# A change to a kernel

A Trainium2 kernel in raw Bass. Each change is traced through the code before it is run; then its result is given, and at the end why.

## The inputs

From the reference program:

~~~python
D_MODEL = 1024
BATCH = 1
SEQ = 512
DEPTH = 2
N_HEADS = 16
HEAD_DIM = 64
A_HEADS = 8
B_HEADS = 8
MOBA_BLOCK = 256
MOBA_TOPK = 3
MOBA_Q_CHUNK = 64
IDX_HEADS = 16
IDX_DIM = 64
DSA_TOPK_MAX = 256
DSA_Q_CHUNK = 128
DILATED_PATTERNS = ((128, 1), (512, 4), (2048, 16))
REL_BUCKETS = 32
REL_MAX_DIST = 128
D_FF = 2816
CONV_WIDTH = 3
RMS_EPS = 1e-6
DEPTH_2 = 1
CTX_LEN = 256
GRID_W = 64
BRANCH_WIDTH = 512
N_BRANCH = 3
A_KV_HEADS = 2
WINDOW = 128
B_KV_HEADS = 2
C_HEADS = 4
C_DK = 128
C_DV = 128
CHUNK = 64
BLOCK = 128
CONV_W = 3
ROPE_THETA = 10000.0
AXIS_ROPE_DIM = HEAD_DIM // 2
N_MOD = 6
EPS = 1e-6
NEG_BIG = -1e30
PROJ_SIZES = (A_HEADS * HEAD_DIM, A_KV_HEADS * HEAD_DIM, A_KV_HEADS * HEAD_DIM,
              B_HEADS * HEAD_DIM, B_KV_HEADS * HEAD_DIM, B_KV_HEADS * HEAD_DIM,
              C_HEADS * C_DK, C_HEADS * C_DK, C_HEADS * C_DK, C_HEADS * C_DV, C_HEADS * C_DV,
              N_BRANCH * D_MODEL)
PROJ_WIDTH = sum(PROJ_SIZES)
def setup_inputs(seed=0):
    out = dict(first_inputs(seed))
    for name, value in second_inputs(seed + 1).items():
        if name != "x":
            out[name + "_2"] = value
    return out
def setup_inputs(seed=0):
    import zlib
    import numpy as np
    out = dict(_drawn_inputs(seed))
    spreads = {}
    factors = {'idx_k_norm': 4.696,
     'attn_norm': 2.96,
     'final_norm': 2.809,
     'ctx_2': 4.4,
     'b_mod_2': 2.826,
     'norm_mix_2': 7.284,
     'norm_ffn_2': 9.971,
     'sink_a_2': 8.0,
     'qn_b_2': 8.0,
     'kn_b_2': 8.0,
     'gn_c_2': 8.0,
     'b_dw_2': 23.633}
    for name, (base, spread) in spreads.items():
        noise = np.random.default_rng([zlib.crc32(name.encode()), seed]).standard_normal(out[name].shape)
        drawn = base * np.exp(spread * noise) if base else spread * noise
        out[name] = jnp.asarray(drawn.astype(out[name].dtype))
    for name, factor in factors.items():
        out[name] = (out[name] * factor).astype(out[name].dtype)
    return out
~~~

## The kernel

This version passes the check below. Parts that the changes do not touch are left out, as marked.

~~~python
import math
from contextlib import ExitStack
import numpy as np
import concourse.bass as bass
from concourse import mybir
F = mybir.dt.float32
R = mybir.dt.float32r
U8 = mybir.dt.uint8
ALU = mybir.AluOpType
ACT = mybir.ActivationFunctionType
AX = mybir.AxisListType
S = 512
D = 1024
KD = 8
DFF = 2816
HALF = 11
CTX = 256
EPS = 1e-6
BIG = 1e30
# ... lines 20 to 23 left out
N_SLOT = HALF * 128
SM = {}
# ... lines 26 to 32 left out
CN = {}
# ... lines 34 to 70 left out
class Queue:
    def __init__(self, sem):
        self.sem, self.n, self.items = sem, 0, []
    def put(self, fn, *waits, inc=1):
        self.items.append((flat(waits), fn, self.sem, inc))
        self.n += inc
        return (self.sem, self.n)
    def dma(self, fn, slot, *waits):
        slot[1] += 16
        self.items.append((flat(waits), fn, slot[0], 16))
        return (slot[0], slot[1])
    def run(self, eng):
        seen = {}
        for waits, fn, sem, inc in self.items:
# ... lines 85 to 89 left out
            if inc:
                ins.then_inc(sem, inc)
def flat(x):
    out = []
    for y in x:
        if y is None:
            continue
        if isinstance(y, list):
            out += flat(y)
        else:
            out.append(y)
    return out
# ... lines 102 to 105 left out
def build_in(nc, t, out, ctx, dbg, stop):
    def sem(name):
        return ctx.enter_context(nc.semaphore(name))
    PE, V, A, P, SP = (Queue(sem(f"s_{x}")) for x in ("pe", "dve", "act", "pool", "sp"))
    base0 = (nc.sbuf_base + 63) // 64 * 64
    top = [base0]
    def sb(name, shape, dt=F, at=None):
        n = int(np.prod(shape[1:])) * (1 if dt == U8 else 4)
        n = (n + 63) // 64 * 64
        if at is None:
            off = top[0]
            top[0] += n
        else:
            off = at
        assert off + n <= nc.sbuf_usable_end, (name, off + n)
        return nc.alloc_sbuf_tensor_at(name, list(shape), dt, offset=off)
    ps = [ctx.enter_context(nc.psum_tensor(f"ps{i}", [128, 1024], F)) for i in range(4)]
    bank = [ps[i // 2][:, (i % 2) * 512:(i % 2) * 512 + 512] for i in range(8)]
    free = [[] for _ in range(8)]
    def slot(name):
        return [sem(name), 0]
    XT = sb("XT", [128, KD, S])
    hH = sb("hH", [128, KD, S], R)
    hL = sb("hL", [128, KD, S], R)
    NR, NH = 3, 3
# ... lines 131 to 134 left out
    tails = [ring_at + i * N_SLOT * 4 + 4096 for i in range(NR + 2 * NH)]
# ... lines 136 to 139 left out
    sc1 = sb("sc1", [128, 64])
    mark0 = top[0]
    def C(name, a=0, b=None):
        lo, hi = CN[name]
        return cn[:, lo + a:(hi if b is None else lo + b)]
    def M(name, a=0, b=None):
        lo, hi = SM[name]
        return sm[:, lo + a:(hi if b is None else lo + b)]
    ident = C("ident")
    d_cn, d_sm, d_x, d_misc = slot("d_cn"), slot("d_sm"), slot("d_x"), slot("d_misc")
    t_sm = SP.dma(lambda e: e.dma_start(sm[:], t["smalls"]), d_sm)
    t_x = SP.dma(lambda e: e.dma_start(XT[:], t["xT"]), d_x)
    t_cn = SP.dma(lambda e: e.dma_start(cn[:], t["consts"]), d_cn)
# ... lines 153 to 161 left out
    def advance():
        while True:
            n = U["load"]
            if n < len(units) and (n < NR or (n - NR) in raw_free):
                kt, nc_ = size(n)
                name, i = units[n]
                dst = rawb[n % NR][:, :kt * nc_]
                src = t[name][i]
# ... lines 170 to 174 left out
            if n < U["load"] and n < U["take"] + 4:
                if U["hs"] < U["rel"] + NH:
                    k = U["hs"] % NH
                    kt, nc_ = size(n)
                    r, H, L = rawb[n % NR][:, :kt * nc_], wHb[k][:, :kt * nc_], wLb[k][:, :kt * nc_]
# ... lines 180 to 202 left out
    def mm(o, l, r, start, stop, *w, inc=0):
        return PE.put(lambda e: e.matmul(o, l, r, start=start, stop=stop), *w, inc=inc)
    def gemm_cols(name, i, parts, *w):
        n, H, L, tok = take(name, i)
        kt = size(n)[0]
        last = None
        for xH, xL, o, xt in parts:
            for k in range(kt):
                mm(o, H[:, k, :], xH(k), k == 0, False, tok, xt[k], *w)
                mm(o, H[:, k, :], xL(k), False, False)
                last = mm(o, L[:, k, :], xH(k), False, k == kt - 1, inc=int(k == kt - 1))
        release(n, last)
        return last
    def gemm_rows16(name, i, parts, *w):
        n, H, L, tok = take(name, i)
        last = None
        for xH, xL, o in parts:
            for k in range(KD):
                mm(o, xH(k), H[:, k, :], k == 0, False, tok, *w)
                mm(o, xH(k), L[:, k, :], False, False)
                last = mm(o, xL(k), H[:, k, :], False, k == KD - 1, inc=int(k == KD - 1))
        release(n, last)
        return last
    def copy(q, o, i, *w, scale=1.0):
        if q is A:
            return A.put(lambda e: e.activation(o, i, ACT.Copy, scale=scale), *w)
        if scale == 1.0:
            return q.put(lambda e: e.tensor_copy(o, i), *w)
        return q.put(lambda e: e.tensor_scalar(o, i, scale, None, ALU.mult), *w)
    def act(o, i, f, *w, **kw):
        return A.put(lambda e: e.activation(o, i, f, **kw), *w)
    def tt(q, o, a, b, op, *w):
        return q.put(lambda e: e.tensor_tensor(o, a, b, op), *w)
    def stt(o, a, s, b, op0, op1, *w):
        return V.put(lambda e: e.scalar_tensor_tensor(o, a, s, b, op0, op1), *w)
    def ts(q, o, a, s1, s2, op0, op1, *w):
        if s2 is None:
            return q.put(lambda e: e.tensor_scalar(o, a, s1, None, op0), *w)
        return q.put(lambda e: e.tensor_scalar(o, a, s1, s2, op0, op1), *w)
# ... lines 242 to 250 left out
    mn = sb("mn", [128, 16, 4])
    den = sb("den", [128, 16, 4])
# ... lines 253 to 257 left out
        return act(o, o, ACT.Exp, a, scale=-0.5), a
    def sumsq(x, n, ones, b, ready):
        a = act(sq[0][:, :n], x, ACT.Square, ready, sq_free[0])
        last = mm(bank[b][:, :n], ones, sq[0][:, :n], True, True, a, t_cn, free[b], inc=1)
# ... lines 262 to 273 left out
    def norm_scale(n, b=7):
        last = mm(bank[b][:, :n], C("ones"), ssum[:, :n], True, True, ss["tok"], t_cn, free[b], inc=1)
        ss["free"] = [last]
        r, a = rsqrt_of(rs[:, :n], bank[b][:, :n], D, last, rs_free[0])
        free[b] = [a]
        return r
    def norm_split(src, n, ready, gain, dH, dL, d_free, shift=None, gtok=None):
        r = norm_scale(n)
        toks = []
        for k in range(KD):
# ... lines 284 to 293 left out
            toks.append([c, d])
            rs_free[0] = [a]
        return toks
# ... lines 297 to 303 left out
    mm(bank[0][0:32, :], rel[:], oh[:, 0:512], True, True, ta, tb)
    a = mm(bank[1][0:32, 0:TOEP - 512], rel[:], oh[:, 512:TOEP], True, True, inc=1)
    a1 = tt(V, mrow[:, 0:512], bank[0][0:32, :], mrow[:, 0:512], ALU.add, a, tc)
    a2 = tt(V, mrow[:, 512:TOEP], bank[1][0:32, 0:TOEP - 512], mrow[:, 512:TOEP], ALU.add, a)
    free[0], free[1] = [a1], [a2]
    t_toep = SP.dma(lambda e: e.dma_start(t["toep"], mrow[:]), d_rel[3], a1, a2)
    advance()
    def toep_src(h):
        return bass.AP(t["toep"].tensor, h * TOEP, [[1, 128], [1, 512]])
    top[0] = mark1
    tm = [sb(f"tm{i}", [128, S]) for i in range(2)]
# ... lines 315 to 425 stand in the diff
        return x.rearrange("p (i n) -> p i n", n=128)[:, :, ::-1]
    def hk(z):
        return lambda k: z[:, k, :]
    xready = {k: [t_x] for k in range(KD)}
    h_done = [[]]
    for k in range(KD):
        add_square(XT[:, k, :], k, t_x)
    def add_x(m, b, tok, scale=None, w=None, square=True):
        if scale is None:
            a = tt(V, XT[:, m, :], bank[b], XT[:, m, :], ALU.add, tok, xready[m])
        else:
            a = stt(XT[:, m, :], bank[b], scale, XT[:, m, :], ALU.mult, ALU.add, tok, xready[m], w)
        free[b] = [a]
# ... lines 439 to 442 left out
    def pe_done():
        return (PE.sem, PE.n)
    dslots = {}
    def debug(name, ap, *w):
        if name in dbg:
            dslots[name] = slot("dbg_" + name)
            tk = SP.dma(lambda e: e.dma_start(dbg[name], ap), dslots[name], *w)
            SP.items.append(([tk], lambda e: None, None, 0))
            return tk
    def xdbg(name):
        tk = debug(name, XT[:], [xready[m] for m in range(8)])
# ... lines 454 to 462 left out
    def mod_unit():
# ... lines 464 to 469 left out
        W_, tok = mbuf[u % 4], m_tok.pop(u)
# ... lines 471 to 491 left out
    def mod_flush():
        flush_later()
        lo, hi = mod_state.get("from", 0), mod_state["n"]
# ... lines 495 to 503 left out
    top[0] = mark1
# ... lines 505 to 513 left out
    def ffn(layer, up, down, gain, taps, cw, cb, spare, start, shift=None, gtok=None, scale=None):
# ... lines 515 to 525 left out
        def conv(b, n, dst, tok, fr):
            off0, j0 = taps[0]
            assert off0 == 0
            a = act(dst, bank[b], ACT.Identity, tok, fr, t_sm, scale=M(cw, j0 * 44 + n, j0 * 44 + n + 1),
                    bias=M(cb, n, n + 1))
            for off, j in taps[1:]:
                w_ = M(cw, j * 44 + n, j * 44 + n + 1)
# ... lines 533 to 538 left out
        for half in range(2):
            g_tok = []
            for j in range(HALF):
# ... lines 542 to 549 left out
                s_ = act(sg[z][:], cg_[z][:], ACT.Silu, ag, ffn_free["sg"][z])
                ffn_free["cg"][z] = [s_]
                p_ = tt(P, sg[z][:], sg[z][:], cv[z][:], ALU.mult, s_, av)
# ... lines 553 to 556 left out
                g_tok.append([gh, gl])
                if spare:
                    while mod_state["loaded"] < min(end, mod_state["n"] + 4):
                        mod_load(mod_state["loaded"])
                    for _ in range(2 if j == 0 else 1):
                        mod_unit()
            h_done[0] = [pe_done()]
            for m in range(8):
                b = 4 + m % 3
                tk = gemm_cols(down, half * 8 + m, [(hk(gH), hk(gL), bank[b], g_tok)], free[b])
                add_x(m, b, tk, None if scale is None else scale(m), gtok, half == 1)
# ... lines 568 to 570 left out
        return [tk, ffn_free["sg"][0], ffn_free["sg"][1], [xready[m] for m in range(8)]]
    TAPS1 = ((0, 2), (1, 1), (2, 0))
    TAPS2 = ((0, 1), (1, 0), (-1, 2))
    def attn_load_bias(h, slot_i, row, need):
        return SP.dma(lambda e: e.dma_start(tm[slot_i][:], toep_src(row)), d_tm[slot_i], t_toep, need)
    top[0] = mark2
# ... lines 577 to 590 stand in the diff
                    gtok=t_sm)
    tk = gemm_cols("we", 0, [(hk(hH), hk(hL), bank[0], hw)], free[0])
    c0 = copy(V, kiT[:], bank[0], tk)
    free[0] = [c0]
    a = sumsq(kiT[:], S, C("blk"), 6, [c0])
    r, a = rsqrt_of(rs[:], bank[6], 64, a, rs_free[0])
    free[6] = [a]
    t_ki = stt(kiT[:], kiT[:], M("idxk"), rs[:], ALU.mult, ALU.mult, r, c0)
    rs_free[0] = [t_ki]
    tk = gemm_rows16("wi", 0, [(lambda k, i=i: hH[:, k, i * 128:i * 128 + 128], lambda k, i=i: hL[:, k, i * 128:i * 128 + 128],
                              bank[1][:, i * 16:i * 16 + 16]) for i in range(4)], hw, free[1])
    w64 = wiR[:].rearrange("p a b -> p (a b)")
    a = ts(V, w64, bank[1][:, 0:64], 0.25, None, ALU.mult, None, tk)
    free[1] = [a]
    tk = mm(bank[1][:, 0:64], C("anti"), w64, True, True, a, t_cn, free[1], inc=1)
    t_wi = copy(V, w64, bank[1][:, 0:64], tk)
    free[1] = [t_wi]
    t_qi = []
    for c in range(8):
        b = c % 4
        tk = gemm_cols("we", 1 + c, [(hk(hH), hk(hL), bank[b], hw)], free[b])
        a = copy((V, A)[c % 2], turned(qiT[:, c, :]), in_blocks(bank[b]), tk)
        free[b] = [a]
        t_qi.append(a)
# ... lines 615 to 617 left out
    for i in range(1, 4):
        W = 128 * (i + 1)
        prev = None
        for h in range(16):
            b, z = 4 + n % 3, n % 2
            p0 = 64 * (h % 2)
            tk = mm(bank[b][:, :W], qiT[p0:p0 + 64, h // 2, i * 128:i * 128 + 128], kiT[p0:p0 + 64, :W], True, True,
                    t_ki, t_qi[h // 2], free[b], inc=1)
            a = act(rl[z][:, :W], bank[b][:, :W], ACT.Relu, tk, sc_free[z], scale=0.125)
            free[b] = [a]
            w_ = wiR[:, i, h:h + 1]
            if h == 0:
                prev = ts(V, sco[i][:], rl[z][:, :W], w_, None, ALU.mult, None, a, t_wi)
            else:
                prev = stt(sco[i][:], rl[z][:, :W], w_, sco[i][:], ALU.mult, ALU.add, a, prev, t_wi)
            sc_free[z] = [prev]
# ... lines 634 to 640 stand in the diff
            src = sco[i]
            prev = t_sco[i]
            for r_ in range(KEEP // 8):
                a = V.put(lambda e, i=i: e.max(m8[:], sco[i][:]), prev)
                prev = V.put(lambda e, i=i: e.match_replace(sco[i][:], m8[:], sco[i][:], LOW), a)
                if r_ % 4 == 3:
                    yield None
            t_sco[i] = ts(V, sco[i][:], sco[i][:], -2e38, BIG, ALU.is_gt, ALU.mult, prev)
            yield None
    def v_unit(name, c, b, dst, key, *w):
        tk = gemm_cols(name, c, [(hk(hH), hk(hL), bank[b], hw)], free[b])
        j = c % 2
        a = copy(A, sq[j][:], bank[b], tk, sq_free[j])
        free[b] = [a]
        flush_later()
        def turn():
            z = 4 + j
            for i in range(4):
                x = PE.put(lambda e, o=bank[z][:, i * 128:i * 128 + 128], i_=sq[j][:, i * 128:i * 128 + 128]:
                           e.transpose(o, i_, ident), a, t_cn, free[z], inc=int(i == 3))
# ... lines 661 to 665 left out
    t_qk = {}
    for c in range(24):
# ... lines 668 to 670 left out
        if kind < 2:
            tk = gemm_cols("we", 9 + c, [(hk(hH), hk(hL), bank[b], hw)], free[b])
            flush_later()
            dst = (qT, kT)[kind][:, g * 4 + cc, :]
            a = copy(A, turned(dst) if kind == 0 else in_blocks(dst), in_blocks(bank[b]), tk,
                     scale=(-0.125, 1.0)[kind])
# ... lines 677 to 683 left out
    for _ in tki:
        pass
    h_done[0] = [pe_done()]
    def run_attn(heads, row0, masked):
        tmt = {}
        st = {"n": 0}
# ... lines 690 to 697 left out
        def qk(h, i):
            p0 = 64 * (h % 2)
            c = h // 2
            W = 128 * (i + 1)
            tok = [t_qk[(c // 4, 0, c % 4)], t_qk[(c // 4, 1, c % 4)]]
            return [(qT[p0:p0 + 64, c, i * 128:i * 128 + 128], kT[p0:p0 + 64, c, :W], 0, W, tok)]
        def bias(h, i):
            k, tok = tmt[h]
            bap = tm[k][:, 384 - 128 * i:512]
            if masked and i > 0:
                z = i % 2
                W = 128 * (i + 1)
                a = tt(P, bz[z][:, :W], bap, sco[i][:], ALU.add, tok, t_sco[i], bz_free[z])
                st["bz"] = (z, a)
                return bz[z][:, :W], [a]
            st["bz"] = None
            return bap, [tok]
        def fill(h, i, m):
            if st["bz"] is not None:
                bz_free[st["bz"][0]] = [m]
            if i == 3:
                k, _ = tmt[h]
                tm_free[k] = [m, st["bz"][1]] if st["bz"] else [m]
# ... lines 721 to 740 stand in the diff
            add_x(m, b, tk)
        h_done[0] = [tk]
        return tk
    tk = mix_out("wo0")
    start = [tk, t_mix]
    if stop > 1:
        fin = ffn(0, "up0", "dn0", att_gain("ffn0"), TAPS1, "cw0", "cb0", True, start)
    xdbg("x1")
    if stop > 2:
        hw = norm_split(lambda k: XT[:, k, :], S, lambda k: xready[k], att_gain("attn1"), hk(hH), hk(hL), h_done[0])
        for c in range(24):
            b = c % 4
            kind, cc = c // 8, c % 8
            if kind < 2:
                tk = gemm_cols("wq1", c, [(hk(hH), hk(hL), bank[b], hw)], free[b])
                dst = (qT, kT)[kind][:, cc, :]
                a = copy(A, turned(dst) if kind == 0 else in_blocks(dst), in_blocks(bank[b]), tk, fin,
                         scale=(-0.125, 1.0)[kind])
                free[b] = [a]
                t_qk[(cc // 4, kind, cc % 4)] = a
            else:
                v_unit("wq1", c, b, vR[:, :, cc * 128:cc * 128 + 128], (cc // 4, kind, cc % 4), fin)
# ... lines 763 to 779 stand in the diff
            a = stt(XT[:, k, :], XT[:, k, :], M("final", k, k + 1), rs[:], ALU.mult, ALU.mult, r, xready[k])
            xready[k] = [a]
            add_square(XT[:, k, :], k, a)
        rs_free[0] = [a]
        tmod = mod_state["tok"]
        gm = sc1[:, 8:16]
        gc = sc1[:, 16:24]
        gf = sc1[:, 24:32]
        g1 = stt(gm, modT[:, 8:16, 0], 1.0, M("mix2"), ALU.add, ALU.mult, tmod, t_sm)
        g2 = stt(gc, modT[:, 8:16, 1], 1.0, M("mix2"), ALU.add, ALU.mult, tmod, t_sm)
        g3 = stt(gf, modT[:, 32:40, 0], 1.0, M("ffn2"), ALU.add, ALU.mult, tmod, t_sm)
        qn8 = ts(V, sc1[:, 32:33], M("qn"), -0.125, None, ALU.mult, None, t_sm)
        nsk = ts(V, sc1[:, 40:48], M("sink"), -1.0, None, ALU.mult, None, t_sm)
        smalls2 = [g1, g2, g3, qn8, nsk]
        f0 = fence()
        join(f0, V, A, P, PE)
# ... lines 796 to 823 stand in the diff
            add_square(ctxT[:, k, :], k, t_ctx)
        hc = norm_split(lambda k: ctxT[:, k, :], CTX, lambda k: [t_ctx], lambda k: gc[:, k:k + 1], hk(hcH),
                        hk(hcL), None, shift=lambda k: modT[:, k, 1:2], gtok=smalls2)
        hboth = [hw, hc]
        hcl = [hc[k] for k in range(KD)]
        def both(b0, b1):
            return [(hk(hH), hk(hL), bank[b0], hw), (hk(hcH), hk(hcL), bank[b1][:, :CTX], hcl)]
        def b128(b, c):
            return bank[b][:, c * 128:c * 128 + 128]
        def b3(x, n):
            return x.rearrange("p (i d) -> p i d", i=n)
        def head_norm(x, n, gain, w, b=7):
            a = sumsq(x, n, C("blk"), b, w)
            r, a1 = rsqrt_of(rs[:, :n], bank[b][:, :n], 64, a, rs_free[0])
            free[b] = [a1]
            a = stt(x, x, gain, rs[:, :n], ALU.mult, ALU.mult, r, w)
            rs_free[0] = [a]
# ... lines 841 to 851 stand in the diff
        def rope(dst, x, w):
            b = 4 + rope_n[0] % 2
            j = rope_n[0] % 2
            rope_n[0] += 1
            a = mm(bank[b], C("rot"), x, True, True, w, t_cn, free[b], inc=1)
            u = tt(V, hf[j][:], bank[b], ropes[:, 1, :], ALU.mult, a, t_rope, hf_free[j])
            free[b] = [u]
            c = tt(P, dst, x, ropes[:, 0, :], ALU.mult, w, t_rope)
            d = tt(P, dst, dst, hf[j][:], ALU.add, c, u)
            hf_free[j] = [d]
            return a, d
        t_k2, t_v2, t_q2 = {}, {}, {}
        for g, (kT2, vR2, uk, uv) in enumerate(((akT, avR, 4, 5), (bkT, bvR, 10, 11))):
            tk = gemm_cols("win", uk, both(0, 1), free[0], free[1])
            a = copy(A, qtmp[g], bank[0], tk, qt_free[g])
            c = copy(A, kT2[:, S:], bank[1][:, :CTX], tk)
            free[0], free[1] = [a], [c]
            if g == 1:
                a = head_norm(qtmp[g], S, M("kn"), [a])
                c = head_norm(kT2[:, S:], CTX, M("kn"), [c])
            x1, x2 = rope(kT2[:, 0:S], qtmp[g], [a])
            qt_free[g] = [x1, x2]
            t_k2[g] = [x2, c]
            tk = gemm_cols("win", uv, both(2, 3), free[2], free[3])
# ... lines 876 to 882 stand in the diff
                tk = gemm_cols("win", (0, 6)[g] + c, [(hk(hH), hk(hL), bank[b], hw)], free[b])
                a = copy(A, qtmp[j], bank[b], tk, qt_free[j], scale=(-0.125, 1.0)[g])
                free[b] = [a]
                if g == 1:
                    a = head_norm(qtmp[j], S, sc1[:, 32:33], [a, qn8])
                x1, x2 = rope((aqT, bqT)[g][:, c, :], qtmp[j], [a])
# ... lines 889 to 895 stand in the diff
            g, h = h // 8, h % 8
            p0 = 64 * (h // 4)
            q = (aqT, bqT)[g][p0:p0 + 64, h % 4, i * 128:i * 128 + 128]
            k = (akT, bkT)[g][p0:p0 + 64, :]
            tok = [t_q2[(g, h % 4)], t_k2[g]]
            if g == 1:
                return [(q, k[:, 0:512], 0, 512, tok), (q, k[:, 512:768], 512, 256, tok)]
            lo, hi = local(i)
            out_ = [(q, k[:, 512:768], 0, 256, tok), (q, k[:, lo * 128:lo * 128 + 256], 256, 256, tok)]
            if hi - lo == 2:
                out_.append((q, k[:, hi * 128:hi * 128 + 128], 512, 128, tok))
            return out_
        def bias2(h, i):
            if h >= 8:
                return None
# ... lines 911 to 933 stand in the diff
        decR = sb("decR", [128, 2, 1024], R)
        uR = sb("uR", [128, 2, 128], R, at=tails[0])
        lmask = [sb(f"lmask{i}", [128, 8 - i, 128], U8, at=tails[1 + i]) for i in range(2)]
        zc = [sb(f"zc{i}", [128, 768]) for i in range(2)]
        vc = sb("vc", [128, 768])
# ... lines 939 to 942 left out
        vr = sb("vr", [128, 6, 128])
        qts = [sb(f"qt{i}", [128, S]) for i in range(2)]
        E4 = sb("E4", [128, 4, 4, 128])
        Z = [in_blocks(ssum[:, :]), in_blocks(hf[1][:, :])]
        scT = in_blocks(hf[0][:, :])
        qa = [in_blocks(sq[i][:, :]) for i in range(2)]
        st8 = [sb(f"st{i}", [128, 3, 128], at=tails[3 + i]) for i in range(3)]
        def state(d, c):
            n_ = 4 * d + c
            return st8[n_ // 3][:, n_ % 3, :]
        def mask(n_):
            return lmask[n_ // 8][:, n_ % 8:n_ % 8 + 1, :].to_broadcast([128, 4, 128])
# ... lines 955 to 967 left out
        z_tk, vc_tk, q_tk, s_tk = {}, {}, {}, {}
# ... lines 969 to 990 left out
        for _ in projections(0):
            pass
        lf_fr, kd_fr, kc_fr, vr_fr, qa_fr, st_fr, sc_fr2 = [], [], [[], []], [], [[], []], [[], []], []
        t6_fr, e_free, z_f = [], [t_lm], [[], []]
        sc_t = None
        for h in range(4):
            gen = projections(h + 1) if h < 3 else iter(())
            qt = in_blocks(qts[h % 2][:, :])
            v_t = None
            qa_t, st_t, kc_t = {}, {}, {}
            for d in range(2):
                zt = z_tk[(h, d)]
                x = act(t6[:], zc[d][:], ACT.Abs, zt, t6_fr)
                x = act(t6[:], t6[:], ACT.Exp, x, scale=-1.0)
                x = act(t6[:], t6[:], ACT.Ln, x, bias=1.0)
                lf_t = stt(lfc[:], zc[d][:], 0.0, t6[:], ALU.min, ALU.subtract, x, zt, lf_fr, kd_fr)
                x = tt(V, t6[:], lfc[:], zc[d][:], ALU.subtract, lf_t)
                z_fr[d] = [x]
                kc_t[d] = act(kcc[d][:], t6[:], ACT.Exp, x, kc_fr[d])
                x = V.put(lambda e: e.tensor_reduce(f6r[:], lfc[:, :].rearrange("p (c n) -> p c n", n=128), AX.X,
# ... lines 1011 to 1017 stand in the diff
                    x = PE.put(lambda e, o=o, i_=lfc[:, c * 128:c * 128 + 128]: e.transpose(o, i_, ident), lf_t,
                               free[2], free[3], inc=int(c == 5))
                lf_fr = [x]
                a1 = copy(A, lfH[:, 0:4, :], b3(bank[2], 4), x)
                a2 = copy(A, lfH[:, 4:6, :], b3(bank[3][:, :CTX], 2), x)
                b1 = tt(V, lfL[:, 0:4, :], b3(bank[2], 4), lfH[:, 0:4, :].bitcast(F), ALU.subtract, a1)
                b2 = tt(V, lfL[:, 4:6, :], b3(bank[3][:, :CTX], 2), lfH[:, 4:6, :].bitcast(F), ALU.subtract, a2)
                free[2], free[3] = [b1], [b2]
                lr_t = [a1, a2, b1, b2]
                for c in range(6):
                    o = b128(6, c) if c < 4 else b128(7, c - 4)
                    xk = PE.put(lambda e, o=o, i_=kcc[d][:, c * 128:c * 128 + 128]: e.transpose(o, i_, ident), kc_t[d],
                                free[6], free[7], inc=int(c == 5))
                next(gen, None)
                mm(bank[4], uR[:, d, :], lfH[:, 0:4, :], True, False, lr_t, free[4], t_u)
                mm(bank[4], uR[:, d, :], lfL[:, 0:4, :], False, True)
                mm(bank[5][:, :CTX], uR[:, d, :], lfH[:, 4:6, :], True, False, free[5])
                x = mm(bank[5][:, :CTX], uR[:, d, :], lfL[:, 4:6, :], False, True, inc=1)
                e1 = act(t6[:, 0:S], bank[4], ACT.Exp, x, kc_t[d])
                e2 = act(t6[:, S:768], bank[5][:, :CTX], ACT.Exp, x)
# ... lines 1038 to 1070 left out
                if d == 1:
                    zi_tok = tt(P, Z[0], in_blocks(kcc[0][:, 0:S]), in_blocks(kcc[1][:, 0:S]), ALU.add, kc_t[0],
                                kc_t[1], z_f[0])
                    for c in range(4):
                        y = mm(b128(2, c), Z[0][:, c, :], qt[:, c, :], True, True, zi_tok, q_tk[h], free[2],
                               inc=int(c == 3))
# ... lines 1077 to 1082 left out
                for grp in range(2):
# ... lines 1084 to 1086 left out
                    for m_ in range(4):
# ... lines 1088 to 1104 left out
                        for c in range(4):
                            x = mm(b128(pb, c), zz[:, c, :], zz[:, c, :], True, True, w1, w2, free[pb],
                                   inc=int(c == 3))
# ... lines 1108 to 1118 left out
            for c in range(4):
                mm(b128(2, c), vr[:, c, :], scT[:, c, :], True, False, v_t, sc_t, free[2])
                mm(b128(2, c), state(0, c), qa[0][:, c, :], False, False, st_t[0], qa_t[0])
                x = mm(b128(2, c), state(1, c), qa[1][:, c, :], False, True, st_t[1], qa_t[1], inc=1)
            vr_fr, sc_fr2 = [x], [x]
# ... lines 1124 to 1130 left out
            y = stt(rs[:], bank[2], M("gn"), rs[:], ALU.mult, ALU.mult, r, x)
            free[2] = [y]
            y = tt(P, yc[:, h, :], yc[:, h, :], rs[:], ALU.mult, y, s_tk[h])
            rs_free[0] = [y]
        tk = debug("yc", yc[:], y)
        f2 = fence()
        join(f2, V, A, P, PE)
        top[0] = mark3
        yH, yL = sb("yH", [128, 12, S], R), sb("yL", [128, 12, S], R)
        acc = [rs, sb("acc1", [128, S])]
# ... lines 1141 to 1151 stand in the diff
        n = 0
        for m in range(8):
            j = m % 2
            for br in range(3):
                z = n % 2
                n += 1
                tk = gemm_cols("win", 32 + 8 * br + m, [(hk(hH), hk(hL), bank[z], hw)], free[z])
                g_ = act(gt[z][:], bank[z], ACT.Sigmoid, tk, gt_f[z])
                free[z] = [g_]
                tk = gemm_cols("wbr", 8 * br + m, [(lambda k, br=br: yH[:, 4 * br + k, :],
                                                    lambda k, br=br: yL[:, 4 * br + k, :], bank[2 + z],
                                                    ty[4 * br:4 * br + 4])], free[2 + z])
                if br == 0:
                    a = tt(V, acc[j][:], bank[2 + z], gt[z][:], ALU.mult, tk, g_, acc_f[j])
                    free[2 + z], gt_f[z] = [a], [a]
                    prev = a
                else:
                    a = tt(V, tmp[z][:], bank[2 + z], gt[z][:], ALU.mult, tk, g_, tmp_f[z])
                    free[2 + z], gt_f[z] = [a], [a]
                    prev = tt(P, acc[j][:], acc[j][:], tmp[z][:], ALU.add, a, prev)
# ... lines 1172 to 1177 left out
        h_done[0] = [tk]
# ... lines 1179 to 1195 left out
        tk = SP.dma(lambda e, k=k: e.dma_start(out[:, k, :], XT[:, k, :]), d_out, a)
# ... lines 1197 to 1201 left out
    def _(e):
        SP.run(e)
    @blk.tensor
    def _(e):
        PE.run(e)
    @blk.vector
    def _(e):
        V.run(e)
    @blk.scalar
    def _(e):
        A.run(e)
    @blk.gpsimd
    def _(e):
# ... lines 1215 to 1217 left out
    def put(name, v):
        c[:, CN[name][0]:CN[name][1]] = v
# ... lines 1220 to 1269 left out
def pack(w, kt=None):
    K, N = w.shape
    return np.ascontiguousarray(w.reshape(K // 128, 128, N // 128, 128).transpose(2, 1, 0, 3)).reshape(
        N // 128, 128, K)
def cols(v):
    return v.reshape(-1, 128).T
def lay(i):
# ... lines 1277 to 1279 left out
    def put(name, v):
        sm[:, SM[name][0]:SM[name][1]] = v
# ... lines 1282 to 1297 left out
    put("sink", np.broadcast_to(g["sink_a_2"].reshape(1, 8), (128, 8)))
# ... lines 1299 to 1302 left out
    o["ctxT"] = np.ascontiguousarray(g["ctx_2"][0].T.reshape(8, 128, CTX).transpose(1, 0, 2))
    o["rel"] = np.concatenate([g["rel_bias"], g["rel_bias"]], 1)
    we = g["w_in_even"][0]
    o["we"] = np.concatenate([pack(np.concatenate([we[:, 4096:4160], we[:, 4096:4160]], 1)), pack(we[:, 3072:4096]),
                              pack(we[:, :3072])], 0)
    o["wi"] = np.ascontiguousarray(we[:, 4160:4176].reshape(8, 128, 16).transpose(1, 0, 2)).reshape(1, 128, 128)
    o["wq1"] = pack(g["w_in_odd"][0])
    for l in range(2):
        o[f"wo{l}"] = pack(g["w_o"][l])
        o[f"up{l}"] = pack(g["w_up"][l])
        o[f"dn{l}"] = np.concatenate([pack(g["w_down"][l][:1408]), pack(g["w_down"][l][1408:])], 0)
    o["wmod"] = pack(g["w_mod_2"][0])
    wi = g["w_in_2"][0]
# ... lines 1316 to 1322 stand in the diff
    return o
def kernel(**inputs):
    import concourse.bacc as _bacc
    from concourse.bass_utils import run_bass_kernel_spmd as _run
    nc = _bacc.Bacc("TRN2", target_bir_lowering=False, num_devices=1)
    arrays = lay(inputs)
    t = {k: nc.dram_tensor(f"in_{k}", v.shape, mybir.dt.from_np(v.dtype), kind="ExternalInput").ap()
         for k, v in arrays.items()}
    t["toep"] = nc.dram_tensor("toep", (32, TOEP), F, kind="Internal").ap()
    out = nc.dram_tensor("out_y", (128, KD, S), F, kind="ExternalOutput").ap()
    build(nc, t, out)
    r = _run(nc, [{f"in_{k}": v for k, v in arrays.items()}], core_ids=[0])
    y = r.results[0]["out_y"]
    return np.ascontiguousarray(y.transpose(2, 1, 0)).reshape(1, S, D)
~~~

## The check

Each version is built for the chip and then run in the instruction-level simulator with its race detector on. The run must end, and the outputs must be finite and agree with the reference within bounds. A version can fail by a data race, a semaphore race, a deadlock, NaN or inf, wrong values, a read of memory that it has not written, or a refusal by the build. The simulator fills memory that was never written with NaN and refuses most reads of bytes that still belong to an earlier tile.

## Change 1, to the kernel above

~~~diff
--- before.py
+++ after.py
@@ -315,111 +315,121 @@
     d_tm = [slot(f"d_tm{i}") for i in range(2)]
     Sp = [sb(f"Sp{i}", [128, S]) for i in range(2)]
     Pr = [sb(f"Pr{i}", [128, S]) for i in range(2)]
-    PT = [sb(f"PT{i}", [128, S]) for i in range(2)]
-    Sp_free, Pr_free, PT_free = [[], []], [[], []], [[], []]
+    Pr.append(sb("Pr2", [128, S]))
+    PT_at = top[0]
+    PT = [sb(f"PT{i}", [128, 4, S]) for i in range(2)]
+    Sp_free, Pr_free, PT_free = [[], []], [[], [], []], [[], []]
     tm_free = [[], []]
-    stat_free = [[]]
     mark2 = top[0]
-    def attention(items, width2, qk, bias, vblk, init, finish, sink=None, fill=None):
+    def fence():
+        return [(q.sem, q.n) for q in (PE, V, A, P)]
+    def join(f, *qs):
+        for q in qs:
+            q.items.append((flat([f]), lambda e: None, None, 0))
+    def attention(items, wide, lead, qk, bias, slots, vpair, init, finish, fill=None):
         st = {}
         n = len(items)
-        for step in range(n + 2):
+        pend = []
+        heads = -1
+        for step in range(n + 4):
+            for f_ in pend:
+                f_()
+            pend = []
             if step < n:
-                h, i, nb = items[step]
-                W = nb * 128
+                h, i = items[step]
+                W = 128 * len(slots(h, i))
                 sbk = step % 2
                 S_ps = ps[sbk]
                 fr = free[2 * sbk] + free[2 * sbk + 1]
                 last = None
                 for lhsT, rhs, col, w_, tok in qk(h, i):
                     last = mm(S_ps[:, col:col + w_], lhsT, rhs, True, True, tok, fr, inc=1)
-                j = step % 2
+                j, jp = step % 2, step % 3
                 bi = bias(h, i)
                 mcol = mn[:, h:h + 1, i]
                 ini = init(h)
                 if bi is None:
-                    assert isinstance(ini, float)
-                    m = V.put(lambda e, o=mcol, x=S_ps[:, :W]: e.tensor_reduce(o, x, AX.X, ALU.min), last,
-                              stat_free[0])
-                    src, sfree = S_ps[:, :W], True
+                    m = V.put(lambda e, o=mcol, x=S_ps[:, :W]: e.tensor_reduce(o, x, AX.X, ALU.min), last)
+                    src = S_ps[:, :W]
                 else:
                     bap, btok = bi
-                    m = V.put(lambda e, o=Sp[j][:, :W], x=S_ps[:, :W], y=bap, c=mcol, ini=ini:
+                    if lead:
+                        copy(V, Sp[j][:, 0:1], ini, Sp_free[j])
+                    m = V.put(lambda e, o=Sp[j][:, lead:lead + W], x=S_ps[:, :W], y=bap, c=mcol, ini=ini:
                               e.tensor_tensor_reduce(o, x, y, 1.0, ini, ALU.add, ALU.min, c),
-                              last, btok, Sp_free[j], stat_free[0])
-                    src, sfree = Sp[j][:, :W], False
+                              last, btok, Sp_free[j])
+                    src = Sp[j][:, :lead + W]
                     free[2 * sbk] = free[2 * sbk + 1] = [m]
-                x = act(Pr[j][:, :W], src, ACT.Exp, m, Pr_free[j], stat_free[0], scale=-1.0, bias=mcol,
+                x = act(Pr[jp][:, :lead + W], src, ACT.Exp, m, Pr_free[jp], scale=-1.0, bias=mcol,
                         accum_out=den[:, h:h + 1, i])
-                if sfree:
+                if bi is None:
                     free[2 * sbk] = free[2 * sbk + 1] = [x]
                 else:
                     Sp_free[j] = [x]
                 if fill is not None:
                     fill(h, i, m)
-                st[step] = dict(x=x, m=m)
+                st[step] = dict(x=x)
             if 1 <= step <= n:
-                q = step - 1
-                h, i, nb = items[q]
-                j = q % 2
-                if width2:
+                h, i = items[step - 1]
+                W = 128 * len(slots(h, i))
+                p_ = Pr[(step - 1) % 3][:, lead:lead + W]
+                dcol = den[:, h:h + 1, i]
+                a = V.put(lambda e, d_=dcol: e.reciprocal(d_, d_), st[step - 1]["x"])
+                st[step - 1]["p"] = ts(V, p_, p_, dcol, None, ALU.mult, None, a)
+            if step >= 3 and step - 3 < n and items[step - 3][1] == 3:
+                h = items[step - 3][0]
+                heads += 1
+                ob = 6 + heads % 2
+                z = heads % len(PT)
+                cover = {}
+                for i in range(4):
+                    for b in slots(h, i):
+                        cover.setdefault(b, []).append(i)
+                order = sorted(cover, key=lambda b: -len(cover[b]))
+                assert len(cover[order[0]]) == 4
+                for b in order:
+                    lo, hi = 128 * cover[b][0], 128 * cover[b][-1] + 128
+                    vap, vtok = vpair(h, b)
+                    last = mm(bank[ob][:, lo:hi], vap, PT[z][:, b, lo:hi], b == order[0], b == order[-1],
+                              st["pt"], vtok, free[ob], inc=int(b == order[-1]))
+                PT_free[z] = [last]
+                st["pt"] = []
+                free[ob], then = finish(h, ob, last)
+                pend.append(then)
+            if 2 <= step <= n + 1:
+                q = step - 2
+                h, i = items[q]
+                j, jp = q % 2, q % 3
+                z = (heads + 1) % len(PT)
+                if wide:
                     T_ps, tb_ = ps[2], [4, 5]
                 else:
                     T_ps, tb_ = ps[2][:, 512 * j:512 * j + 512], [4 + j]
-                last = None
-                for b in range(nb):
-                    last = PE.put(lambda e, o=T_ps[:, b * 128:b * 128 + 128], x=Pr[j][:, b * 128:b * 128 + 128]:
-                                  e.transpose(o, x, ident), st[q]["x"], t_cn, [free[z] for z in tb_],
-                                  inc=int(b == nb - 1))
-                Pr_free[j] = [last]
-                eq = (V, A)[q % 2]
-                c = copy(eq, PT[j][:, :nb * 128], T_ps[:, :nb * 128], last, PT_free[j])
-                for z in tb_:
-                    free[z] = [c]
-                st[q]["pt"] = c
-            if step >= 2:
-                q = step - 2
-                h, i, nb = items[q]
-                j = q % 2
-                ob = 6 + h % 2
-                last = None
-                for b in range(nb):
-                    vap, vtok = vblk(h, i, b)
-                    last = mm(bank[ob][:, i * 64:i * 64 + 64], PT[j][:, b * 128:b * 128 + 128], vap, b == 0,
-                              b == nb - 1, st[q]["pt"], vtok, free[ob] if i == 0 else None, inc=int(b == nb - 1))
-                PT_free[j] = [last]
-                if i == 3:
-                    ds = []
-                    if sink is not None:
-                        s_ = sink(h)
-                        a = ts(V, sc1[:, 0:4], mn[:, h, :], s_, None, ALU.add, None, st[q]["m"], t_sm, sink_free[0])
-                        a = act(sc1[:, 4:8], sc1[:, 0:4], ACT.Exp, a)
-                        a = tt(V, den[:, h, :], den[:, h, :], sc1[:, 4:8], ALU.add, a, st[q]["x"])
-                        sink_free[0] = [a]
-                        ds = [a]
-                    a = V.put(lambda e, x=den[:, h, :]: e.reciprocal(x, x), st[q]["x"], ds)
-                    o3 = bank[ob][:, 0:256].rearrange("p (i d) -> p i d", i=4)
-                    dd = den[:, h:h + 1, :].rearrange("p a i -> p i a").to_broadcast([128, 4, 64])
-                    a = tt(V, finish(h), o3, dd, ALU.mult, a, last)
-                    free[ob] = [a]
-                    st["done"] = a
-        stat_free[0] = [st["done"]]
-        return st["done"]
-    sink_free = [[]]
-    def rows_to_cols(src, nchunk, dH, dL, ready, d_free, rows=None):
-        toks = []
-        for c in range(nchunk):
-            b = c % 4
-            last = None
-            for i in range(4):
-                last = PE.put(lambda e, o=bank[b][:, i * 128:i * 128 + 128], x=src(i, c): e.transpose(o, x, ident),
-                              ready, t_cn, free[b], inc=int(i == 3))
-            x = (rows or in_blocks)(bank[b])
-            a = copy(A, in_blocks(dH(c)), x, last, d_free)
-            d = tt(V, in_blocks(dL(c)), x, in_blocks(dH(c)).bitcast(F), ALU.subtract, a, d_free)
-            free[b] = [d]
-            toks.append([a, d])
-        return toks
+                bs = slots(h, i)
+                for n_ in range(len(bs)):
+                    c_ = n_ * 128
+                    last = PE.put(lambda e, o=T_ps[:, c_:c_ + 128], x=Pr[jp][:, lead + c_:lead + c_ + 128]:
+                                  e.transpose(o, x, ident), st[q]["p"], t_cn, [free[y] for y in tb_],
+                                  inc=int(n_ == len(bs) - 1))
+                Pr_free[jp] = [last]
+                runs = []
+                for n_, b in enumerate(bs):
+                    if runs and b == runs[-1][1] + runs[-1][2]:
+                        runs[-1][2] += 1
+                    else:
+                        runs.append([n_, b, 1])
+                cs_ = []
+                for k_, (n_, b, w_) in enumerate(runs):
+                    eq = (A, V)[(q + k_) % 2]
+                    cs_.append(copy(eq, PT[z][:, b:b + w_, i * 128:i * 128 + 128],
+                                    T_ps[:, n_ * 128:(n_ + w_) * 128].rearrange("p (b n) -> p b n", n=128), last,
+                                    PT_free[z]))
+                for y in tb_:
+                    free[y] = list(cs_)
+                st["pt"] = st.get("pt", []) + cs_
+        for f_ in pend:
+            f_()
+        return fence()
     def in_blocks(x):
         return x.rearrange("p (i n) -> p i n", n=128)
     def turned(x):
@@ -577,14 +587,13 @@
     qT = sb("qT", [128, 8, S])
     kT = sb("kT", [128, 8, S])
     vR = sb("vR", [128, 4, D])
-    mixed = sb("mixed", [128, 4, D])
-    kiT = PT[0]
+    kiT = Pr[2]
     wiR = sb("wiR", [128, 4, 16])
     sco = [None] + [sb(f"sco{i}", [128, 128 * (i + 1)]) for i in range(1, 4)]
     m8 = sb("m8", [128, 8])
     rl = Pr
     bz = sq
-    qiT = mixed[:, :, :].rearrange("p a b -> p (a b)").rearrange("p (c n) -> p c n", c=8)
+    qiT = sb("qiT", [128, 8, S], at=PT_at)
     def att_gain(name):
         return lambda k: M(name, k, k + 1)
     hw = norm_split(lambda k: XT[:, k, :], S, lambda k: xready[k], att_gain("attn0"), hk(hH), hk(hL), None,
@@ -634,7 +643,6 @@
             n += 1
         prev = tt(V, sco[i][:, W - 128:W], sco[i][:, W - 128:W], C("causal"), ALU.add, prev, t_cn)
         t_sco[i] = prev
-    qi_free = [tk]
     topk_prog = []
     def topk_steps():
         for i in range(1, 4):
@@ -721,20 +729,27 @@
                 later = [x for x in heads if x not in tmt]
                 if later:
                     need(later[0])
-        def vblk(h, i, b):
+        def vpair(h, b):
             c = h // 2
-            return vR[:, b, h * 64:h * 64 + 64], [t_qk[(c // 4, 2, c % 4)]]
-        return attention([(h, i, i + 1) for h in heads for i in range(4)], False, qk, bias, vblk, lambda h: BIG,
-                         lambda h: mixed[:, :, h * 64:h * 64 + 64], fill=fill)
+            return vR[:, b, c * 128:c * 128 + 128], [t_qk[(c // 4, 2, c % 4)]]
+        def finish(h, ob, tok):
+            p0, c = 64 * (h % 2), h // 2
+            x = turned(bank[ob][p0:p0 + 64, :])
+            H, L = in_blocks(hH[p0:p0 + 64, c, :]), in_blocks(hL[p0:p0 + 64, c, :])
+            a = copy(A, H, x, tok, h_done[0])
+            free_ = []
+            def low():
+                d = tt(V, L, x, H.bitcast(F), ALU.subtract, a, h_done[0])
+                free_.append(d)
+                mt[c] += [a, d]
+            return free_, low
+        return attention([(h, i) for h in heads for i in range(4)], False, 0, qk, bias,
+                         lambda h, i: list(range(i + 1)), vpair, lambda h: BIG, finish, fill)
     bz_free = sq_free
-    free[6] = free[6] + qi_free
-    free[7] = free[7] + qi_free
-    V.put(lambda e: e.memset(sc1[:, 60:61], 0.0), qi_free)
+    mt = [[] for _ in range(8)]
     t_mix = run_attn(list(range(8)), 0, False)
     t_mix = run_attn(list(range(8, 16)), 0, True)
-    debug("mixed0", mixed[:], t_mix)
     def mix_out(wo):
-        mt = rows_to_cols(lambda i, c: mixed[:, i, c * 128:c * 128 + 128], 8, hk(hH), hk(hL), t_mix, h_done[0], turned)
         for m in range(8):
             b = 4 + m % 3
             tk = gemm_cols(wo, m, [(hk(hH), hk(hL), bank[b], mt)], free[b])
@@ -763,17 +778,12 @@
         flush_later()
         h_done[0] = [pe_done()]
         for f_ in (tm_free, Sp_free, Pr_free, PT_free):
-            f_[0], f_[1] = f_[0] + flat([fin]), f_[1] + flat([fin])
-        stat_free[0] = stat_free[0] + flat([fin])
+            f_[:] = [y + flat([fin]) for y in f_]
+        mt = [[] for _ in range(8)]
         t_mix = run_attn(list(range(16)), 16, False)
         tk = mix_out("wo1")
         fin = ffn(1, "up1", "dn1", att_gain("ffn1"), TAPS1, "cw1", "cb1", True, [tk, t_mix])
         xdbg("x2")
-    def fence():
-        return [(q.sem, q.n) for q in (PE, V, A, P)]
-    def join(f, *qs):
-        for q in qs:
-            q.items.append((flat([f]), lambda e: None, None, 0))
     if stop > 3:
         r = norm_scale(S)
         for k in range(KD):
@@ -796,28 +806,29 @@
         top[0] = mark1
         hcH = sb("hcH", [128, KD, CTX], R)
         hcL = sb("hcL", [128, KD, CTX], R)
-        mixed2 = sb("mixed2", [128, 4, D])
+        mixed2 = sb("mixed2", [128, 8, S])
         yc_at = top[0]
         yc = sb("yc", [128, 4, S])
         mark3 = top[0]
-        Sp = [sb(f"Sq{i}", [128, 768]) for i in range(2)]
-        Pr = [sb(f"Pq{i}", [128, 768]) for i in range(2)]
-        PT = [sb(f"PU{i}", [128, 768]) for i in range(2)]
+        Sp = [sb(f"Sq{i}", [128, 641]) for i in range(2)]
+        Pr = [sb(f"Pq{i}", [128, 768]) for i in range(3)]
+        PT = [sb("PU", [128, 6, S])]
         aqT = sb("aqT", [128, 4, S])
         bqT = sb("bqT", [128, 4, S])
         akT, bkT = sb("akT", [128, 768], at=yc_at), sb("bkT", [128, 768])
-        avR, bvR = sb("avR", [128, 6, 128]), sb("bvR", [128, 6, 128])
+        avR, bvR = [[sb(f"{x}{i}", [128, 3, 128], at=tails[2 * (x == "bvR") + i]) for i in range(2)]
+                    for x in ("avR", "bvR")]
         ropes = sb("ropes", [128, 2, S], at=yc_at + 3072)
         band = sb("band", [128, 1152])
         d_b2 = [slot(f"d_b2{i}") for i in range(5)]
         ctxT = mixed2[:, :, :].rearrange("p a b -> p (a b)")[:, 0:2048].rearrange("p (k n) -> p k n", k=8)
-        qtmp = [mixed2[:, 2, 0:512], mixed2[:, 2, 512:1024]]
+        qtmp = [mixed2[:, 4, :], mixed2[:, 5, :]]
         qt_free = [[], []]
         t_ctx = SP.dma(lambda e: e.dma_start(ctxT, t["ctxT"]), d_b2[0], f0)
         t_rope = SP.dma(lambda e: e.dma_start(ropes[:], t["ropes"]), d_b2[1], f0)
         t_band = SP.dma(lambda e: e.dma_start(band[:], t["band"]), d_b2[2], f0)
         for z in (Sp_free, Pr_free, PT_free):
-            z[0], z[1] = [], []
+            z[:] = [[] for _ in z]
         hw = norm_split(lambda k: XT[:, k, :], S, lambda k: xready[k], lambda k: gm[:, k:k + 1], hk(hH), hk(hL),
                         h_done[0], shift=lambda k: modT[:, k, 0:1], gtok=smalls2)
         for k in range(KD):
@@ -841,11 +852,11 @@
             return a
         def turn6(dst, src, b0, b1, *w):
             for c in range(6):
-                o = b128(b0, c) if c < 4 else b128(b1, c - 4)
+                o = b128((b0, b1)[c // 3], c % 3)
                 x = PE.put(lambda e, o=o, i_=src[:, c * 128:c * 128 + 128]: e.transpose(o, i_, ident), list(w), t_cn,
                            free[b0], free[b1], inc=int(c == 5))
-            a = copy(V, dst[:, 0:4, :], b3(bank[b0], 4), x)
-            c = copy(V, dst[:, 4:6, :], b3(bank[b1][:, :CTX], 2), x)
+            a = copy(V, dst[0], b3(bank[b0][:, 0:384], 3), x)
+            c = copy(V, dst[1], b3(bank[b1][:, 0:384], 3), x)
             free[b0], free[b1] = [a], [c]
             return [a, c]
         rope_n = [0]
@@ -876,7 +887,7 @@
             a = copy(A, Pr[g][:, 0:S], bank[2], tk)
             c = copy(A, Pr[g][:, S:768], bank[3][:, :CTX], tk)
             free[2], free[3] = [a], [c]
-            t_v2[g] = turn6(vR2, Pr[g], 4, 5, a, c)
+            t_v2[g] = turn6([y[:, :, :] for y in vR2], Pr[g], 4, 5, a, c)
         for g in range(2):
             for c in range(4):
                 b, j = c % 4, c % 2
@@ -889,7 +900,7 @@
                 qt_free[j] = [x1, x2]
                 t_q2[(g, c)] = x2
         mixed_ready = [qt_free[0], qt_free[1], hc]
-        join(mixed_ready, V)
+        join(mixed_ready, V, A)
         def local(i):
             return max(i - 1, 0), min(i + 1, 3)
         def qk2(h, i):
@@ -911,23 +922,23 @@
             lo, hi = local(i)
             n_ = 256 + 128 * (hi - lo + 1)
             return (band[:, 640:640 + n_] if i == 0 else band[:, 0:n_]), [t_band]
-        def vblk2(h, i, b):
-            g, h = h // 8, h % 8
-            if g == 0:
-                blk_ = 4 + b if b < 2 else local(i)[0] + b - 2
-            else:
-                blk_ = b
-            return (avR, bvR)[g][:, blk_, 64 * (h // 4):64 * (h // 4) + 64], [t_v2[g]]
-        def nb2(h, i):
+        def slots2(h, i):
             lo, hi = local(i)
-            return 6 if h >= 8 else 2 + hi - lo + 1
-        sink_free[0] = []
-        tA = attention([(h, i, nb2(h, i)) for h in range(8) for i in range(4)], True, qk2, bias2, vblk2,
-                       lambda h: sc1[:, 40 + h:41 + h], lambda h: mixed2[:, :, h * 64:h * 64 + 64],
-                       sink=lambda h: M("sink", h, h + 1))
-        tB = attention([(h, i, 6) for h in range(8, 16) for i in range(4)], True, qk2, bias2, vblk2,
-                       lambda h: BIG, lambda h: mixed2[:, :, h * 64:h * 64 + 64])
-        tk = debug("yab", mixed2[:], tA, tB)
+            return list(range(6)) if h >= 8 else [0, 1] + [2 + b for b in range(lo, hi + 1)]
+        def vpair2(h, b):
+            g = h // 8
+            blk_ = b if g else (4 + b if b < 2 else b - 2)
+            return (avR, bvR)[g][blk_ // 3][:, blk_ % 3, :], [t_v2[g]]
+        t_mx = {}
+        def finish2(h, ob, tok):
+            p0 = 64 * (h % 8 // 4)
+            a = copy((V, A)[h % 2], mixed2[p0:p0 + 64, 4 * (h // 8) + h % 4, :], bank[ob][p0:p0 + 64, :], tok)
+            return [a], lambda: None
+        attention([(h, i) for h in range(8) for i in range(4)], True, 1, qk2, bias2, slots2, vpair2,
+                  lambda h: sc1[:, 40 + h:41 + h], finish2)
+        t_mx = attention([(h, i) for h in range(8, 16) for i in range(4)], True, 0, qk2, bias2, slots2, vpair2,
+                         lambda h: BIG, finish2)
+        tk = debug("yab", mixed2[:], t_mx)
         f1 = fence()
         join(f1, V, A, P, PE)
         top[0] = mark3
@@ -1011,7 +1022,7 @@
                                                     ALU.add), lf_t)
                 f6_t = act(f6[:, d, :], f6r[:], ACT.Exp, x, st_fr[d])
                 if d == 0:
-                    v_t = turn6(vr, vc, 6, 7, vc_tk[h], vr_fr)
+                    v_t = turn6([vr[:, 0:3, :], vr[:, 3:6, :]], vc, 6, 7, vc_tk[h], vr_fr)
                     vc_fr[0] = v_t
                 for c in range(6):
                     o = b128(2, c) if c < 4 else b128(3, c - 4)
@@ -1141,11 +1152,11 @@
         gt, tmp = sq, hf
         top[0] = mark1
         mH, mL = sb("mH", [128, KD, S], R), sb("mL", [128, KD, S], R)
-        ty = rows_to_cols(lambda i, c: mixed2[:, i, c * 128:c * 128 + 128], 8, hk(yH), hk(yL), [tA, tB], None)
-        join(pe_done(), V, A, P)
-        for c in range(4):
-            a = copy(A, yH[:, 8 + c, :], yc[:, c, :])
-            b = tt(P, yL[:, 8 + c, :], yc[:, c, :], yH[:, 8 + c, :].bitcast(F), ALU.subtract, a)
+        ty = []
+        for c in range(12):
+            src = mixed2[:, c, :] if c < 8 else yc[:, c - 8, :]
+            a = copy(A, yH[:, c, :], src)
+            b = tt((V, P)[c % 2], yL[:, c, :], src, yH[:, c, :].bitcast(F), ALU.subtract, a)
             ty.append([a, b])
         acc_f, gt_f, tmp_f = [rs_free[0], []], sq_free, hf_free
         tm_ = []
@@ -1316,7 +1327,8 @@
     perm = np.concatenate([np.arange(h * 64, h * 64 + 64) for c in range(4) for h in (c, c + 4)])
     aq, bq = wi[:, :512][:, perm], wi[:, 768:1280][:, perm]
     o["win"] = pack(np.concatenate([aq, wi[:, 512:768], bq, wi[:, 1280:]], 1))
-    o["wbr"] = np.concatenate([pack(g["w_branch_2"][0, n]) for n in range(3)], 0)
+    wb = g["w_branch_2"][0]
+    o["wbr"] = np.concatenate([pack(wb[0][perm]), pack(wb[1][perm]), pack(wb[2])], 0)
     o["wout"] = pack(g["w_out_2"][0])
     o["up2"] = pack(g["w_up_2"][0])
     o["dn2"] = np.concatenate([pack(g["w_down_2"][0][:1408]), pack(g["w_down_2"][0][1408:])], 0)
~~~

### Trace

Step 1. Hunks in order.
- Attention: three `Pr`, `PT` as [128,4,512], `fence`/`join` moved up. The loop now normalises `Pr` in place, gathers a whole head in `PT`, and issues PV into bank 6 or 7 once per head.
- `mixed` goes; `kiT = Pr[2]`, `qiT` sits at `PT_at`. `qi_free` and the memset of `sc1[:,60:61]` go.
- `run_attn`: `vpair`, `finish`, `mt`. Layer 1 widens the free lists.
- Second block: `mixed2` [128,8,512], new `Sp/Pr/PT`, `avR/bvR` in ring tails, `join` gains A.
- `turn6` splits 3+3; `slots2`, `vpair2`, `finish2`; `ty` copies directly; `wbr` rows permuted.

Step 2. Pipeline over the first head (first block). Step 0: QK in banks 0-1, `m`, Exp into `Pr[0]`. Step 1: reciprocal waits on `st[0]["x"]`, then `ts` waits on the reciprocal. Step 2: transposes wait on `st[q]["p"]`, copies fill `PT[0]` slot 0. Items 1-3 follow; item 3 is copied at step 5. Step 6: `items[3][1] == 3`, `heads` becomes 0, bank 6, `PT[0]`, waiting on all of `st["pt"]`. The list is cleared before item 4's copies use z=1. The last head's PV falls at step n+2, inside `range(n + 4)`; the last `pend` runs at n+3.

Step 3. Can `Pr` be overwritten early? Step 3 writes `Pr[0]` with `Pr_free[0]`, set by the transposes at step 2. That is the needed wait. `Sp_free` alternates with Exp's token. With a single `PT` in block two, step 6 sets `PT_free[0] = [last]` before item 4's copies take it, so z=0 is guarded.

Step 4. Cyclic wait? PE at step 6 issues QK(6), PV(head 0), transposes(4). PV waits for copies traced at step 5; A's finish copy comes after Exp(6), which needs QK(6), `m` and step 5's transposes. V's `low` is traced at step 7, after A's copy. Every wait points to an earlier-traced instruction, so no cycle forms.

Step 5. `free[ob]` receives an empty list `free_`. Is it read while empty? `low` appends at the start of the next step; the same bank is used again two heads later. The same list object then holds `d`, which waited on `a`, so both reads are covered.

Step 6. PSUM accumulation. First block: block 0 covers i=0..3 and starts the whole bank; block 1 adds columns 128:512, block 2 256:512, block 3 384:512. Window heads: slots are [0,1,2,3], [0,1,2,3,4], [0,1,3,4,5], [0,1,4,5]. Coverage of 2 is {0,1}, 3 is {0,1,2}, 4 is {1,2,3}, 5 is {2,3}: all contiguous, and slot 0 starts all columns. No unwritten `PT` block is read.

Step 7. Do the two `PT` copies meet in PSUM? For i=2 the runs are slots 0-1 and 3-5, so A and V split them: one reads T_ps columns 0:256, the other 256:640. Both touch bank 4, all quadrants, and both wait only on `last`; nothing orders them. For i=3 the columns are 0:256 and 256:512, again bank 4. The Trainium skill's PSUM page counts a ScalarE read with a VectorE read of one bank and quadrant as a collision on the chip. The bytes are disjoint and neither access writes PSUM; the `PT` destinations are disjoint too. Under byte-based race accounting this is no race, and the values are right; under strict bank accounting it fails. This stays open as the main risk.

Step 8. `kiT` in `Pr[2]`: `rl[z]` uses only z=0,1. Exp writes `Pr[2]` at step 2 after `m`, which waits on a PE count later than every index matmul. `qiT` needs 16384 bytes; two `PT` of 8192 start at `PT_at`. `PT` copies wait on transposes later in PE order, and matmuls complete in order. The removed `qi_free` protected `mixed`; nothing now needs it.

Step 9. First-block `finish`: output dims sit on partitions p0:p0+64, and `vap` holds the pair's 128 dims, so head parity selects the half. Queries were reversed in blocks; `turned` reverses back. The copy waits on `h_done[0]`, set by `pe_done()` before each run. `mt[c]` gathers both heads' tokens and `mix_out` waits on `xt[k]`. Rebinding `mt` is seen through the closure. Layer 1 adds `fin` to every buffer list, the third `Pr` included.

Step 10. Sink. `Sp[:,0:1]` gets -sink, then `tensor_tensor_reduce` fills from column 1; A waits on `m`, a later V count that includes the copy. Exp of +sink+m enters `den` once. Width 641 fits `Sp`, 641 fits `Pr`. Transposes start at `lead + c_`. Heads 8-15 use lead 0 and 768 columns.

Step 11. `avR/bvR`: tails have 5632-4096=1536 bytes; 3·128·4=1536. Earlier down-weight use is closed for V by `join(f0, V, ...)`; V writes all six blocks. Later `uR`, `lmask`, `st8` share tails; the waits of their loads are in lines left out. For the window heads the block map sends context slots 0,1 to blocks 4,5 and others to b-2, matching `qk2`.

Step 12. `mixed2`: `ctxT` is chunks 0-3, `qtmp` 4 and 5; the joined waits now cover V and A, both writers in `finish2`. Chunk h%4, half h%8//4 matches `perm`'s (c, c+4), which reorders weight rows for both branches. P never writes it.

Step 13. Direct `ty`: f2 joins all engines, covering old data under `yH`. `mL` lies over `mixed2`, but its results depend on all three branches' matmuls, hence every `ty` token. V and P take SBUF operands. The removed join guarded nothing else printed.

Step 14. Space after `mark1`: second block 40960 + 5248 + 9216 + 12288 + 16384 + 3072 + 4608 = 91776 bytes. The later `yH`, `yL`, `acc1` layout of the passing code reaches 40960+49152+2048=92160. First block: 30720+49152+256+4608+64=84800. Both stay below that existing extent.

Step 15. `turn6` writes 384 columns in each bank and V reads both, into matching halves of `vr`. Nothing mismatches.

Step 16. Ordering, indices, space and numerics close. The riskiest new access is the pair of A/V reads of bank 4; only `last` precedes both, and their disjoint bytes, with no writer, are what keep it from a data race. A bank-level check would make it B. The forecast is a pass, with that reservation.

Verdict before the run: it passes the check (chance of passing: 66 in 100).

### Result

The version failed with a data race.

~~~text
PsumBankConflict: PSUM bank conflict (core 0): Activation READ(ps2) and the earlier DVE READ(ps2) both use PSUM bank 4, partitions 0-31, and nothing orders them: the earlier instruction is DVE instruction #1839 and engine Activation is only synchronized with DVE instructions through #1836.
Prior Instruction I-16950 : DVE TensorCopy wait:S[s_pe]>=672 out=[dt.float32@PU_121_set+1792:[[3072, 128], [512, 3], [1, 128]]] in=[dt.float32@ps2_set+256:[[1024, 128], [1, 384]]]  update:S[s_dve]++1
Current Instruction I-20592 : ACT Activation wait:S[s_pe]>=672 out=[dt.float32@PU_121_set+256:[[3072, 128], [512, 2], [1, 128]]] in=[dt.float32@ps2_set:[[1024, 128], [1, 256]], 0, 1, 0] func=ActivationFunctionType.Copy  update:S[s_act]++1
~~~

## Trying a fix

Step 7 found this. The message's DVE copy (`ps2` columns 256 to 639) and Activation copy (0 to 255) are the two runs of i=2; both wait only for `s_pe` 672. `eq = (A, V)[(q + k_) % 2]` splits them. One engine per item removes the split between A and V; i=3 has the same slip.

~~~diff
--- before.py
+++ after.py
@@ -420,6 +420,6 @@
                         runs.append([n_, b, 1])
                 cs_ = []
-                for k_, (n_, b, w_) in enumerate(runs):
-                    eq = (A, V)[(q + k_) % 2]
+                eq = (A, V)[q % 2]
+                for n_, b, w_ in runs:
                     cs_.append(copy(eq, PT[z][:, b:b + w_, i * 128:i * 128 + 128],
                                     T_ps[:, n_ * 128:(n_ + w_) * 128].rearrange("p (b n) -> p b n", n=128), last,
~~~

Both runs of an item now read banks 4 and 5 from one engine's queue, and the next item's transposes still wait for every copy through `free[y]`, so the alternation between items stays ordered. No count, address or tile changes. The remaining risk lies past the stop: the loads of `uR` and `lmask` into tails that now hold `avR` and `bvR`, whose waits are left out, and the values of the second block. A pass is likely. Chance of passing: 84 in 100.

The patched version passed the check.

The run confirms that one engine per item removes the conflict and that nothing past it fails the check; the patched version was not run on a chip. The patch cures the fault: one engine now makes both reads. Two details of the try are off. For i=3 both runs lie in bank 4 alone. Counts between the copies do change: both copies of i=2 now raise `s_act` and both of i=3 raise `s_dve`, and `put` forms the tokens anew. It gives up the overlap of A and V within one item's copies, while items still alternate engines. The forecast's worry about `uR` and `lmask` rested on left-out waits; no failure appeared there. The printed code shows no other place to mend.

## Why change 1 failed

In PSUM the rule between two different engines goes by bank and quadrant, for reads against reads as well; the message applies it, and the Trainium skill's PSUM page is its source. Before the change each item had one copy, and the next transposes into the same bank waited for it through `free`.

A chip would be exposed (not run): the page reports `PSUM_COLLISION`, status 1004 and wrong data for ScalarE and VectorE reads that overlap in time.

The trace in hindsight. Step 7 found the exact pair and the rule, but left open whether "byte-based race accounting" or "strict bank accounting" applies. The check's description names "a data race" and does not say that it counts by bytes, while the page cited in that step counts reads against reads. With no wait between the two copies, the printed code already gave the failure.

Step 16 then decided it wrongly: disjoint bytes without a writer do not "keep it from a data race" in PSUM, and "Ordering, indices, space and numerics close" contradicted the risk left open in step 7.

The space sums of step 14 and the slot coverage of step 6 recount correctly, and the patched version passed with both unchanged.

To carry over. For PSUM accesses by different engines among TensorE, ScalarE and VectorE, such as the copies of a split evacuation, compute every bank and quadrant that each one touches. Where two share a bank and quadrant, require that waits order one after the other, directly or through another engine; disjoint columns and read-only access do not excuse them.
